# A change to a kernel

A Trainium2 kernel in raw Bass. Each change is traced through the code before it is run; then its result is given, and at the end why.

## The inputs

From the reference program:

~~~python
D_MODEL = 1024
BATCH = 1
SEQ = 512
DEPTH = 1
DEC_BATCH = 1
DEC_SEQ = 64
PAST_LEN = 512
CHUNK = 64
N_META = 16
RET_HEADS = 4
RET_DK = 64
RET_DV = 128
SWA_HEADS = 8
SWA_KV_HEADS = 2
SWA_HD = 64
WINDOW = 128
ROPE_THETA = 10000.0
N_GROUPS = 4
EXPERTS_PER_GROUP = 8
N_EXPERTS = N_GROUPS * EXPERTS_PER_GROUP
TOP_K_IN_GROUP = 2
EXPERT_FF = 256
EPS = 1e-6
NEG_INF = -1e30
RET_Q = RET_HEADS * RET_DK
RET_V = RET_HEADS * RET_DV
SWA_Q = SWA_HEADS * SWA_HD
SWA_KV = SWA_KV_HEADS * SWA_HD
MIX_WIDTH = RET_V + SWA_Q
IN_WIDTH = 2 * RET_Q + 2 * RET_V + SWA_Q + 2 * SWA_KV
SPLIT_POINTS = (RET_Q, 2 * RET_Q, 2 * RET_Q + RET_V, 2 * RET_Q + 2 * RET_V,
                2 * RET_Q + 2 * RET_V + SWA_Q, 2 * RET_Q + 2 * RET_V + SWA_Q + SWA_KV)
kernel_name = "hymba_retention_swa_hmoe_stream_step"
_drawn_inputs = setup_inputs
def setup_inputs(seed: int = 0) -> dict:
    key = jax.random.key(seed)
    ks = jax.random.split(key, 20)
    def nrm(k, shape, scale):
        return jax.random.normal(k, shape, jnp.float32) * scale
    return {
        "x_prompt": nrm(ks[0], (BATCH, SEQ, D_MODEL), 1.0),
        "x_sample": nrm(ks[1], (DEC_BATCH, DEC_SEQ, D_MODEL), 1.0),
        "cache_ret_state": nrm(ks[2], (DEPTH, DEC_BATCH, RET_HEADS, RET_DK, RET_DV), 0.1),
        "cache_swa_k": nrm(ks[3], (DEPTH, DEC_BATCH, WINDOW, SWA_KV_HEADS, SWA_HD), 1.0),
        "cache_swa_v": nrm(ks[4], (DEPTH, DEC_BATCH, WINDOW, SWA_KV_HEADS, SWA_HD), 1.0),
        "meta_tokens": nrm(ks[5], (N_META, D_MODEL), 1.0),
        "norm1_g": 1.0 + nrm(ks[6], (DEPTH, D_MODEL), 0.01),
        "w_in": nrm(ks[7], (DEPTH, D_MODEL, IN_WIDTH), D_MODEL ** -0.5),
        "q_norm_g": 1.0 + nrm(ks[8], (DEPTH, SWA_HD), 0.01),
        "k_norm_g": 1.0 + nrm(ks[9], (DEPTH, SWA_HD), 0.01),
        "ret_norm_g": 1.0 + nrm(ks[10], (DEPTH, RET_V), 0.01),
        "attn_sinks": nrm(ks[11], (DEPTH, SWA_HEADS), 0.5),
        "w_out": nrm(ks[12], (DEPTH, MIX_WIDTH, D_MODEL), MIX_WIDTH ** -0.5),
        "norm2_g": 1.0 + nrm(ks[13], (DEPTH, D_MODEL), 0.01),
        "w_group": nrm(ks[14], (DEPTH, D_MODEL, N_GROUPS), D_MODEL ** -0.5),
        "w_expert": nrm(ks[15], (DEPTH, D_MODEL, N_EXPERTS), D_MODEL ** -0.5),
        "w_gate": nrm(ks[16], (DEPTH, N_EXPERTS, D_MODEL, EXPERT_FF), D_MODEL ** -0.5),
        "w_up": nrm(ks[17], (DEPTH, N_EXPERTS, D_MODEL, EXPERT_FF), D_MODEL ** -0.5),
        "w_down": nrm(ks[18], (DEPTH, N_EXPERTS, EXPERT_FF, D_MODEL), EXPERT_FF ** -0.5),
    }
def setup_inputs(seed=0):
    import zlib
    import numpy as np
    out = dict(_drawn_inputs(seed))
    spreads = {}
    factors = {'norm1_g': 3.028,
     'q_norm_g': 8.0,
     'k_norm_g': 5.223,
     'ret_norm_g': 2.754,
     'attn_sinks': 8.0,
     'norm2_g': 3.124}
    for name, (base, spread) in spreads.items():
        noise = np.random.default_rng([zlib.crc32(name.encode()), seed]).standard_normal(out[name].shape)
        drawn = base * np.exp(spread * noise) if base else spread * noise
        out[name] = __import__('jax').numpy.asarray(drawn.astype(out[name].dtype))
    for name, factor in factors.items():
        out[name] = (out[name] * factor).astype(out[name].dtype)
    return out
~~~

## The kernel

This version passes the check below. Parts that the changes do not touch are left out, as marked.

~~~python
from contextlib import ExitStack
import numpy as np
import concourse.bass as bass
from concourse import mybir
ALU = mybir.AluOpType
ACT = mybir.ActivationFunctionType
F32 = mybir.dt.float32
F32R = mybir.dt.float32r
I32 = mybir.dt.int32
AX_X = mybir.AxisListType.X
P = 128
D = 1024
KD = D // P
SEQ, DEC, NMETA = 512, 64, 16
T_TOK = SEQ + DEC
T_ALL = T_TOK + NMETA
NT = 5
TAIL = 4
CH = 64
PAST = 512
RH, RDK, RDV = 4, 64, 128
QH, HD = 8, 64
# ... lines 23 to 26 left out
T_BOTH = T_TOK + DEC
NG, EPG = 4, 8
NE = NG * EPG
NPAIR = NE // 2
FF = 256
# ... lines 32 to 34 left out
LAST = NPAIR - 1
# ... lines 36 to 38 left out
CAP = 64
LEVELS = T_TOK // CAP
PER_LEVEL = 7
EPS = 1e-6
NEG = -1e30
# ... lines 44 to 49 left out
OUT_K = [4, 5, 6, 7, 0, 1, 2, 3]
ORDER = [TAIL, 0, 1, 2, 3]
UNITS = [(t, g, hh) for t in ORDER for hh in range(2) for g in range(2)]
RUNITS = [(t, par) for t in ORDER for par in range(2)]
# ... lines 54 to 59 stand in the diff
ENTRY = {e: i for i, e in enumerate(ENTRIES)}
def job_of(c, t):
    return NT * c + ORDER.index(t)
def halves():
# ... lines 64 to 71 left out
def plan():
    lots = halves()
    at = {x: n for n, x in enumerate(lots)}
    before = [[] for _ in range(len(lots) + 8)]
    after = [[] for _ in range(len(lots) + 8)]
# ... lines 77 to 141 left out
    for m in reversed(range(len(RUNITS))):
        after[r0 + late[m]].insert(len(after[r0 + late[m]]) if m in (1, 3, 5, 6, 7) else 0, ("rm", m))
    after[r0 + len(RUNITS) + 1].append(("states_out",))
    for n in range(2):
        for i, t in enumerate(ORDER):
            s = done(OUT0 + n, t)
# ... lines 148 to 153 stand in the diff
        if s < len(lots):
            order.append(("job",) + lots[s])
        order += after[s] + behind[s]
    free, held, steps = list(range(SIDES)), {}, []
    aside = {}
# ... lines 159 to 165 stand in the diff
        bank = held.get(key)
        if x[0:2] == ("job", SKV) and x[2] in ORDER[2:]:
            if x[2] not in aside:
                aside[x[2]] = free.pop(0)
# ... lines 170 to 181 left out
def hi_cols(t):
    lo = P * t + (DEC if t == TAIL else 0)
# ... lines 184 to 188 left out
def constants():
    p = np.arange(P)
    at, cols = {}, []
    def put(name, a):
        a = np.asarray(a, np.float32).reshape(P, -1)
        lo = sum(c.shape[1] for c in cols)
        at[name] = (lo, lo + a.shape[1])
# ... lines 196 to 200 left out
    put("slots", np.tile(p // CAP * CAP + 8 * turn + np.where(turn % 2, 7 - engine, engine) + 1, (P, 1)))
# ... lines 202 to 207 left out
    half = HD // 2
# ... lines 209 to 211 left out
    put("cos", np.concatenate([cos, cos], -1).transpose(1, 0, 2))
    put("sin", np.concatenate([-sin, sin], -1).transpose(1, 0, 2))
    gamma = 1.0 - 2.0 ** (-5.0 - np.arange(RH))
    step = np.stack([p, np.where(p < DEC, p, p - DEC)], 0)[..., None] + 1.0
    q_scale = gamma ** step
    k_scale = gamma ** -step * RDK ** -0.5
# ... lines 218 to 224 stand in the diff
    put("zeros", np.zeros((P, D)))
    return np.ascontiguousarray(np.concatenate(cols, 1)), at
def root_steps(eng, step, x, tmp, out=None):
    u, y, a = tmp[:, 0], tmp[:, 1], tmp[:, 2]
    step(eng.tensor_scalar(y.bitcast(I32), x.bitcast(I32), -0.5, float(0x5F1FFFF9), ALU.mult, ALU.add))
# ... lines 230 to 240 left out
def stream_step(nc, consts, x_prompt, x_sample, cache_ret_state, cache_swa_k, cache_swa_v,
# ... lines 242 to 245 left out
    _, at = constants()
# ... lines 247 to 255 left out
    with ExitStack() as ctx:
        def sb(name, shape, dt=F32):
            return ctx.enter_context(nc.sbuf_tensor(name, shape, dt))
# ... lines 259 to 261 left out
        def const(name, rows=P):
            return cst[0:rows, at[name][0]:at[name][1]]
        ident, iota, slots = const("ident"), const("iota"), const("slots")
# ... lines 265 to 268 left out
        with nc.sbuf_tensor("x_units", [P, 2, KD * FF], F32):
            with nc.sbuf_tensor("x_row", [P, 1, D], F32) as x_row:
                pass
        with nc.sbuf_tensor("x_sb", [P, NT, D], F32) as x_sb:
            pass
        with nc.sbuf_tensor("w_moe_x", [P, 2, KD * FF], F32) as w_moe_x:
# ... lines 275 to 287 left out
        small = sb("small", [P, 160])
        counting = sb("counting", [P, 2, P], F32R)
        soft = sb("soft", [P, DEEP, 16])
        neg_sinks = sb("neg_sinks", [P, QH // 2])
        ssq2 = sb("ssq2", [P, 2, NT])
        rstd2 = sb("rstd2", [P, NT])
        ms = sb("ms", [P, NT * QH])
# ... lines 295 to 307 left out
        def sba(name, shape, dt=F32):
# ... lines 309 to 341 left out
        with nc.sbuf_tensor("w_raw", [P, RING, 512], F32) as w_raw:
# ... lines 343 to 347 left out
        xgT = sb("xgT", [P, 2, KD, P])
# ... lines 349 to 351 left out
        logits = sb("logits", [P, NT, NG + NE])
        r4 = sb("r4", [P, NT, NG])
        r4b = sb("r4b", [P, NT, NG])
        oh_g = sb("oh_g", [P, NT, NG])
        with nc.sbuf_tensor("w_router", [P, KD, NG + NE], F32) as w_router:
            pass
        glu_b = sb("glu_b", [P, FF])
        sb("to_slots", [P, 80])
        with nc.sbuf_tensor("units_ahead_oh", [P, OH_UNIT, KD * FF], F32):
            with nc.sbuf_tensor("oh_last", [P, 2, NT, P], F32R) as oh_last:
                pass
        w_moe_a = sb("w_moe_a", [P, UNITS_A, KD * FF])
        with nc.sbuf_tensor("units_ahead", [P, FIN_UNIT - UNITS_A, KD * FF], F32):
            with nc.sbuf_tensor("y_last", [P, 2, 2, D], F32R) as y_last:
                pass
        w_moe_b = sb("w_moe_b", [P, UNITS_B, KD * FF])
        rows = sb("rows", [P, 2, D])
        with nc.sbuf_tensor("row_oh", [P, 2 * NT, P], F32R) as row_oh:
            pass
# ... lines 371 to 376 stand in the diff
            return 2 * m + e if p == 0 else gu_unit(p, e) + m
        def xg(p):
            b = p % XROWS
            return rows[:, b, :] if b < 2 else x_row[:, 0, :] if b == 2 else y_sb[:, b - 3, :]
        over_rows = rows[:, 1, :]
        rides, rides_l = ssq_qk[:, 0:NPAIR], ssq_qk[:, NPAIR:2 * NPAIR]
        def units(i, n):
            i %= NUNIT
# ... lines 385 to 394 stand in the diff
        cand = sb("cand", [P, NT, EPG])
        oh = sb("oh", [P, 2, NT, NE])
        pair_wr = const("cos").rearrange("p (j c) -> p j c", c=2 * NPAIR)
        rank_k, row_k, row_l = small[:, 60:70], small[:, 70:80], small[:, 80:90]
        lvl_a, lvl_b, level0 = small[:, 130:140], small[:, 140:150], small[:, 150:151]
        pair_dst = sb("pair_dst", [P, 2 * NT, 2 * NPAIR], F32R)
# ... lines 401 to 414 left out
        banks = ctx.enter_context(nc.psum_tensor("banks", [P, 8, 512], F32))
        acc2, sideA = banks[:, 0:2, :], banks[:, 2:8, :]
        acc, side = banks[:, 0:NT, :], banks[:, NT:8, :]
        side3 = side[:, 2, :]
        found = acc[:, NT - 1, :]
# ... lines 420 to 427 left out
        half_used = sem("half_used")
# ... lines 429 to 445 left out
        dve_step = sem("dve_step")
# ... lines 447 to 481 left out
        sq2 = sem("sq2")
        rstd2_rdy = sem("rstd2_rdy")
        ms2_rdy = sem("ms2_rdy")
        hn_out = sem("hn_out")
        rows_clear = sem("rows_clear")
# ... lines 487 to 489 left out
        lg_ev = sem("lg_ev")
        r_exp = sem("r_exp")
        r_expd = sem("r_expd")
        m_ready = sem("m_ready")
        rank_ps = sem("rank_ps")
        oh_ready = sem("oh_ready")
        idx_ps = sem("idx_ps")
# ... lines 497 to 557 left out
        nth = {}
# ... lines 559 to 586 left out
        def _(sp):
# ... lines 588 to 637 left out
            sp.wait_ge(acc_done, NT * OUT1)
            sp.dma_start(units(gu_unit(3, 0), 1)[:, 0, :], gate_v[6]).then_inc(gu_in[3], 16)
            sp.wait_ge(half_used, OUT1)
# ... lines 641 to 643 left out
            sp.wait_ge(acc_done, NJ)
# ... lines 645 to 649 left out
            sp.wait_ge(sq2, 2 * NT)
# ... lines 651 to 697 left out
            for t in range(NT):
# ... lines 699 to 701 left out
                else:
                    sp.dma_start(ys, y_tok(t, 0)[0:DEC, :]).then_inc(fin_out, 16)
            sp.wait_ge(fin_out, 16 * NT)
        @block.gpsimd
        def _(pool):
            def alone():
                pool.sem_inc(pool_pass, 1)
# ... lines 709 to 715 left out
            def step(ins):
                ins.then_inc(root_step, 1)
                steps[0] += 1
                pool.wait_ge(root_step, steps[0])
            def low(e, b):
# ... lines 721 to 724 left out
                pool.wait_ge(hi_done, nth["hi", e])
                nc.gpsimd.tensor_tensor(w_lo[:, s, :], w_raw[:, s, :], w_hi[:, s, :].bitcast(F32), ALU.subtract
                                        ).then_inc(split, 1)
            def factors(c, t, b):
# ... lines 729 to 732 left out
                pool.wait_ge(raw_sq_used, nth["sums", c, t])
                step(nc.gpsimd.tensor_scalar(ms[:, 0:n], ssq_qk[:, cols], 1.0 / HD, EPS, ALU.mult, ALU.add))
                root_steps(nc.gpsimd, step, ms[:, 0:n], root[:, :, 0:n], rstd_qk[:, cols])
                pool.sem_inc(qk_root, 1)
            def ret_root(m, b):
# ... lines 738 to 742 left out
                root_steps(nc.gpsimd, step, ms_r[0:R, q, :], root_r[0:R, q])
                pool.sem_inc(root_ready, 1)
            does = {"lo": low, "root": factors, "ro": ret_root, "small_in": small_in}
            for kind, *args in STEPS:
# ... lines 747 to 753 stand in the diff
            y2 = root_steps(nc.gpsimd, step, ms[:, 0:NT], root[:, :, 0:NT])
            nc.gpsimd.tensor_copy(rstd2[:, :], y2).then_inc(rstd2_rdy, 1)
            def gather(p):
# ... lines 757 to 786 left out
            with pool.If(n_most > CAP):
# ... lines 788 to 790 left out
                with pool.Fori(1, LEVELS) as lv:
                    pool.wait_ge(L_idx, lv)
                    alone()
                    with pool.Fori(0, NPAIR) as p:
# ... lines 795 to 809 left out
                                                bounds_check=2 * T_TOK - 1, oob_is_err=False).then_inc(L_out, 16)
                        pool.wait_ge(L_out, it * 16 + 16)
                        pool.sem_inc(L_done, 1)
# ... lines 813 to 819 stand in the diff
            busy = {b: [] for b in range(SIDES)}
            def take(b):
                for s, n in busy[b]:
                    pe.wait_ge(s, n)
            def xT(t, half, b):
                n = nth["xT", t, half]
# ... lines 826 to 830 left out
                xv = x_sb[0:R, t, :].rearrange("p (q k) -> p k q", k=KD)
                take(b)
                for j in range(4):
# ... lines 834 to 839 stand in the diff
                out = c >= OUT0
                R = out_rows(t) if out else rows_of(t)
                width = CHUNKS[c][1] if not out else 512
# ... lines 843 to 855 left out
                if c == OUT0:
                    if half == 0:
                        pe.wait_ge(o_hi, 4 * i + 4)
                        pe.wait_ge(o_lo, 4 * i + 4)
                    else:
# ... lines 861 to 866 stand in the diff
                    cols = slice(256 * (kk % 2), 256 * (kk % 2) + 256) if c == SKV else slice(0, 512)
                    wh, wl = w_hi[:, e % RING, cols], w_lo[:, e % RING, cols]
                    if not out:
                        a_hi, a_lo = xT_hi[half][:, kk % 4, :], xT_lo[half][:, kk % 4, :]
# ... lines 871 to 886 left out
                elif i == NT - 1 and SKV < c:
                    l.then_inc(half_used, 1)
            def kT(t, b):
                R = rows_of(t)
                take(b)
                pe.wait_ge(posted, nth["post", SKV, TAIL if t == TAIL else 0])
# ... lines 893 to 898 left out
            def qT(t, b):
                R = out_rows(t)
                take(b)
                pe.wait_ge(posted, nth["post", SQ, t])
# ... lines 903 to 910 left out
            def rT_(t, b):
                R = rows_of(t)
                take(b)
                pe.wait_ge(posted, nth["post", RQK, t])
# ... lines 915 to 920 left out
            def score(i, b):
# ... lines 922 to 926 left out
                pe.wait_ge(qT_ev, nth["qT", t])
# ... lines 928 to 953 left out
            def value(i, b):
# ... lines 955 to 961 left out
                for c2 in range(2 if t < TAIL else 1):
                    if t == TAIL:
                        lots = [(cache_v[:, gc], 0, P), (sv[0:n, t, gc], 1, n)]
                    else:
                        before = v_shift[:, t, gc] if c2 else (sv[:, t - 1, gc] if t else None)
# ... lines 967 to 981 left out
            def meta_state(par, b):
                take(b)
                pe.wait_ge(acc_free, job_of(RV, TAIL) + 1)
                pe.wait_ge(posted, nth["post", RQK, TAIL])
# ... lines 986 to 990 left out
            def ret_scores(m, b):
# ... lines 992 to 998 left out
                pe.wait_ge(rT_ev, nth["rT", t])
# ... lines 1000 to 1051 left out
            def ret_T(m, b):
# ... lines 1053 to 1061 left out
            def hid_T(n, t, b):
# ... lines 1063 to 1065 left out
                for j in range(4):
                    lo = 512 * n + P * j
# ... lines 1068 to 1070 left out
            def logit(n, t, b):
# ... lines 1072 to 1080 left out
                busy[b] = [(lg_ev, nth["logit", n, t])]
            does = {"xT": xT, "job": job, "kT": kT, "qT": qT, "rT": rT_, "score": score, "pT": probs_T,
                    "value": value, "meta_state": meta_state, "ra": ret_scores, "ro": ret_out, "rm": ret_T,
                    "hT": hid_T, "logit": logit}
# ... lines 1085 to 1108 stand in the diff
                gv = of.rearrange("p (q k) -> p k q", k=KD)
                for k in range(KD):
                    l = nc.tensor.transpose(into[:, k // 4, (k % 4) * P:(k % 4) * P + P], gv[:, k, :], ident)
                return l
# ... lines 1113 to 1174 left out
            find_rows(32, pair_wr, row_oh.bitcast(F32)).then_inc(wr_ps, 1)
# ... lines 1176 to 1216 left out
            with pe.If(n_most > CAP):
                pe.wait_ge(y_ev, NPAIR)
                pe.sem_inc(L_xt, 1)
# ... lines 1220 to 1267 left out
        def _(act):
            af = nc.scalar.activation
            steps = [0]
            def step(ins):
                ins.then_inc(act_step, 1)
                steps[0] += 1
                act.wait_ge(act_step, steps[0])
# ... lines 1275 to 1290 left out
            def row_square(t, b):
# ... lines 1292 to 1298 left out
                af(rqk[0:R, 0:2, :].rearrange("p a n -> p (a n)"), x_sb[0:R, t, :], ACT.Square,
                   accum_out=ssq[0:R, t:t + 1]).then_inc(sq_done, 1)
# ... lines 1301 to 1329 left out
            def squares_of(c, t, b):
# ... lines 1331 to 1334 left out
                else:
                    act.wait_ge(raw_sq_used, nth["sums", c, t] - 1)
                    af(h_sq[0:R, :], sq[0:R, ORDER.index(t) % 2].rearrange("p h g d -> p (h g d)"), ACT.Square
                       ).then_inc(raw_sq, 1)
            def gate_of(t, b):
# ... lines 1340 to 1342 left out
                if both_parts(RG, t):
                    act.wait_ge(raw_sq_used, 2 * NT)
                    af(tail_lo[0:DEC, :], acc2[DEC:2 * DEC, j % 2, :], ACT.Copy, scale=r1_up).then_inc(fold_lo, 1)
                    return
                af(gate[0:R, t, :], acc2[0:R, j % 2, :], ACT.Sigmoid, scale=rstd1[0:R, t:t + 1]).then_inc(gate_z, 1)
            def gate_sum(t, b):
                act.wait_ge(fold_sum, 1)
                af(tail_lo[0:DEC, :], gate[0:DEC, t, :], ACT.Sigmoid).then_inc(gate_z, 1)
# ... lines 1351 to 1369 left out
            def kT(t, b):
                R = rows_of(t)
                act.wait_ge(k_ps, nth["kT", t])
                if t == TAIL:
                    nc.scalar.copy(skT[:, CACHE0:CACHE0 + P], sideA[:, b, P:2 * P])
                nc.scalar.copy(skT[:, P * t:P * t + R], sideA[:, b, 0:R]).then_inc(kT_ev, 1)
            def rT_(t, b):
                R = rows_of(t)
                act.wait_ge(r_ps, nth["rT", t])
# ... lines 1379 to 1381 left out
                nc.scalar.copy(rT[:, i % 2, :, 0:R],
                               sideA[:, b, :].rearrange("p (j n) -> p j n", j=4)[:, :, 0:R]).then_inc(rT_ev, 1)
            def row_factors(t, b):
                act.wait_ge(qk_root, nth["root", SQ, t])
# ... lines 1386 to 1412 left out
            def value(i, b):
# ... lines 1414 to 1416 left out
                nc.scalar.copy(mix_hi[:, 2 * g + hh, P * t:P * t + R], sideA[:, b, 0:R]).then_inc(o_hi, 1)
            def ret_out(m, b):
# ... lines 1419 to 1424 left out
                af(squares[0:R, m % DEEP, :], sideA[0:R, b, 2 * P:], ACT.Square).then_inc(ro_sq, 1)
            def ret_T(m, b):
# ... lines 1427 to 1436 left out
            def square(n, t, b):
                R = out_rows(t)
                act.wait_ge(*evicted(job_of(OUT0 + n, t)))
                act.wait_ge(ssq_clear, 2)
                if nth["square", n, t] > 1:
                    act.wait_ge(sq2, nth["square", n, t] - 1)
# ... lines 1443 to 1449 stand in the diff
                    "states_out": states_out, "square": square}
            for kind, *args in STEPS:
                if kind in does:
# ... lines 1453 to 1455 left out
            af(small[:, 20:25], small[:, 25:30], ACT.Exp).then_inc(r_expd, 1)
            af(small[:, 155:156], ident[:, 0:1], ACT.Sigmoid)
            def pair_exp(p):
                of = wr[:, 0, p:p + 1] if p < LAST else small[:, 157:158]
# ... lines 1460 to 1462 left out
                af(glu_a[:, :], acc[:, p % 2, 0:FF], ACT.Sigmoid, scale=of).then_inc(e_exp, 1)
# ... lines 1464 to 1475 left out
            with act.If(n_most > CAP):
                act.wait_ge(y_out[0], YOUT[0])
                act.wait_ge(y_out[1], YOUT[1])
                act.sem_inc(L_ye, 1)
                act.sem_inc(L_done, 1)
# ... lines 1481 to 1490 left out
        def _(dve):
            tt = nc.vector.tensor_tensor
            ts = nc.vector.tensor_scalar
            stt = nc.vector.scalar_tensor_tensor
            red = nc.vector.tensor_reduce
            steps = [0]
            def step(ins):
                ins.then_inc(dve_step, 1)
                steps[0] += 1
                dve.wait_ge(dve_step, steps[0])
            step(nc.vector.memset(ssq[:, :], 1.0))
            dve.sem_inc(ssq_clear, 1)
            step(nc.vector.memset(ssq_qk[:, :], 1.0))
            step(nc.vector.memset(ssq2[:, :, :], 1.0))
            dve.sem_inc(ssq_clear, 1)
            def lows_done(n):
                return n if n < 8 else n + 2
            def xT_low(n):
# ... lines 1509 to 1511 left out
                tt(xT_lo[half][:, :, P * t:P * t + R], part[:, half, :, 0:R],
                   xT_hi[half][:, :, hi_cols(t)].bitcast(F32), ALU.subtract).then_inc(xt_lo, 1)
# ... lines 1514 to 1527 left out
            def rows_factor(b):
# ... lines 1529 to 1531 left out
                dve.sem_inc(rstd_ready, 1)
                nc.vector.tensor_copy(r1_up, rstd1[0:DEC, TAIL:TAIL + 1]).then_inc(rstd_ready, 1)
            def tables(a, b):
# ... lines 1535 to 1545 left out
                table, by = (rope_gk, 1.0) if a else (rope_gq, HD ** -0.5)
# ... lines 1547 to 1552 left out
            def counts(b):
                lo = at["before"][0]
# ... lines 1555 to 1671 left out
            def norm(i, b):
# ... lines 1673 to 1678 left out
                tt(p, p, v[:, 12:12 + nc2].unsqueeze(2).to_broadcast([P, nc2, KEYS]), ALU.mult).then_inc(s_prob, 1)
            def value(i, b):
# ... lines 1681 to 1683 left out
                tok = slice(P * t, P * t + R)
                lo = mix_lo[:, 2 * g + hh, tok] if t < TAIL else mix_hi[:, 2 * g + hh, T_TOK:T_BOTH]
                tt(lo, sideA[:, b, 0:R], mix_hi[:, 2 * g + hh, tok].bitcast(F32), ALU.subtract).then_inc(o_lo, 1)
# ... lines 1687 to 1694 left out
            def ret_scores(m, b):
# ... lines 1696 to 1699 left out
                tt(ret_aT[0:R, m % DEEP, :, 0:R], sideA[0:R, b, 0:2 * P].rearrange("p (j n) -> p j n", j=2)[:, :, 0:R],
                   causal[0:R, 0:R].unsqueeze(1).to_broadcast([R, 2, R]), ALU.mult).then_inc(ra_ev, 1)
            def ret_out(m, b):
# ... lines 1703 to 1709 left out
                tmp = h_b[hs, 0:2 * RDV].rearrange("p (i v) -> p i v", i=2)
# ... lines 1711 to 1716 left out
                ts(ms_r[0:R, q, :], ssq[0:R, 0:2], 1.0 / RDV, EPS, ALU.mult, ALU.add).then_inc(ms_ready, 1)
            def gate_of(t, b):
                R = rows_of(t)
                j = job_of(RG, t)
                if both_parts(RG, t):
                    dve.wait_ge(fold_lo, 2)
                    stt(out=gate[0:DEC, t, :], in0=acc2[0:DEC, j % 2, :], scalar=rstd1[0:DEC, t:t + 1],
                        in1=tail_lo[0:DEC, :], op0=ALU.mult, op1=ALU.add).then_inc(fold_sum, 1)
                    return
                dve.wait_ge(gate_z, ORDER.index(t) + 1)
                stt(out=gate[0:R, t, :], in0=acc2[0:R, j % 2, :], scalar=rstd1[0:R, t:t + 1], in1=gate[0:R, t, :],
                    op0=ALU.mult, op1=ALU.mult).then_inc(gate_ev, 1)
            def gate_sum(t, b):
                dve.wait_ge(gate_z, 1)
                tt(gate[0:DEC, t, :], gate[0:DEC, t, :], tail_lo[0:DEC, :], ALU.mult).then_inc(gate_ev, 1)
            def ret_norm(m, b):
# ... lines 1733 to 1735 left out
                dve.wait_ge(gate_ev, ORDER.index(t) + 1)
# ... lines 1737 to 1746 left out
            def ret_T(m, b):
# ... lines 1748 to 1753 left out
                tt(part_r[:, q, :, 0:R], sideA[:, b, 0:2 * P].rearrange("p (j n) -> p j n", j=2)[:, :, 0:R],
                   retgT[:, par:4:2].unsqueeze(2).to_broadcast([P, 2, R]), ALU.mult).then_inc(rm_part, 1)
                dve.wait_ge(rm_hi, m + 1)
                dst = (slice(None), slice(par, 4, 2), slice(P * t, P * t + R))
                lo = xT_lo_a[dst] if t < TAIL else xT_hi_a[:, par:4:2, T_TOK:T_BOTH]
                tt(lo, part_r[:, q, :, 0:R], xT_hi_a[dst].bitcast(F32), ALU.subtract).then_inc(rm_lo, 1)
# ... lines 1760 to 1777 left out
            def hid_T(n, t, b):
# ... lines 1779 to 1783 left out
                tt(hnT[:, q % DEEP, :, 0:R], sideA[:, b, :].rearrange("p (j n) -> p j n", j=4)[:, :, 0:R],
                   g2_both[:, 1, 4 * n:4 * n + 4].unsqueeze(2).to_broadcast([P, 4, R]), ALU.mult
                   ).then_inc(hT_ev, 1)
            def logit(n, t, b):
                R = out_rows(t)
# ... lines 1789 to 1845 stand in the diff
            step(tt(o2_sum, o2[:, :, :, 0], o2[:, :, :, 1], ALU.add))
# ... lines 1847 to 1867 stand in the diff
                return ts(idx[:, :], found[:, 0:2 * NPAIR], FAR, None, ALU.add)
            def to_wr():
                return nc.vector.tensor_copy(wr[:, :, :].rearrange("p c a -> p (c a)"), found[:, 32:32 + 2 * NPAIR])
            dve.wait_ge(idx_ps, 1)
# ... lines 1872 to 1875 left out
            def rows_in(p, at=side):
# ... lines 1877 to 1880 left out
                tt(xgT[:, u], at[:, 0:2, :].rearrange("p b (j n) -> p (b j) n", j=4),
                   g2T.unsqueeze(2).to_broadcast([P, KD, P]), ALU.mult).then_inc(xg_ev, 1)
# ... lines 1883 to 1885 left out
            dve.sem_inc(r_exp, 1)
# ... lines 1887 to 1897 left out
            dve.sem_inc(wr_ready, 1)
# ... lines 1899 to 1901 left out
            dve.sem_inc(slots_ready, 1)
# ... lines 1903 to 1916 left out
            def act_in(p):
# ... lines 1918 to 1920 left out
                of = wr[:, :, p] if p < LAST else small[:, 157:159]
                glu_steps(p % 2, p, [of[:, c:c + 1] for c in range(2)]).then_inc(e_act, 1)
# ... lines 1923 to 1931 left out
            dve.sem_inc(wr_ev, 1)
            dve.wait_ge(xg_half, 1)
            for half in range(2):
# ... lines 1935 to 1937 left out
                tt(xgT[:, 0, ks], side[:, half, :].rearrange("p (j n) -> p j n", j=4),
                   g2T[:, ks].unsqueeze(2).to_broadcast([P, 4, P]), ALU.mult).then_inc(xg_ev if half else xg_half_ev, 1)
# ... lines 1940 to 1961 left out
            def lows(q):
                of = xg(LAST - 1 + q)
# ... lines 1964 to 1979 left out
            with dve.If(n_most > CAP):
                for u in range(2):
                    dve.wait_ge(y_out[u], YOUT[u])
                with dve.Fori(1, LEVELS) as lv:
# ... lines 1984 to 1992 left out
                    dve.sem_inc(L_oh, 1)
# ... lines 1994 to 1998 left out
                    with dve.Fori(0, NPAIR) as p:
                        it = (lv - 1) * NPAIR + p
                        dve.wait_ge(L_xt, it + 2)
                        tt(xgT[:, 0], side[:, 0:2, :].rearrange("p b (j n) -> p (b j) n", j=4),
                           g2T.unsqueeze(2).to_broadcast([P, KD, P]), ALU.mult).then_inc(L_xe, 1)
# ... lines 2004 to 2022 left out
            lows(1)
            sums_in(0)
            sums_in(1)
# ... lines 2026 to 2032 stand in the diff
        "w_in", "q_norm_g", "k_norm_g", "ret_norm_g", "attn_sinks", "w_out", "norm2_g", "w_group",
        "w_gate", "w_up", "w_down"]
_OUTS = [(1, SEQ, D), (1, DEC, D), (1, 1, RH, RDK, RDV), (1, 1, WINDOW, 2, HD), (1, 1, WINDOW, 2, HD),
         (1, 1, RH, RDK, RDV), (1, 1, WINDOW, 2, HD), (1, 1, WINDOW, 2, HD)]
def kernel(**inputs):
# ... lines 2038 to 2042 left out
    table, _ = constants()
    arrays, args = {"in_consts_dram": table}, []
    args.append(nc.dram_tensor("in_consts_dram", table.shape, _mybir.dt.float32, kind="ExternalInput").ap())
    for name in _INS:
# ... lines 2047 to 2055 left out
        args.append(nc.dram_tensor(f"in_{name}_dram", a.shape, _mybir.dt.from_np(a.dtype), kind="ExternalInput").ap())
    for i, shape in enumerate(_OUTS):
        args.append(nc.dram_tensor(f"out_{i}_dram", shape, _mybir.dt.float32, kind="ExternalOutput").ap())
# ... lines 2059 to 2061 left out
~~~

## The check

Each version is built for the chip and then run in the instruction-level simulator with its race detector on. The run must end, and the outputs must be finite and agree with the reference within bounds. A version can fail by a data race, a semaphore race, a deadlock, NaN or inf, wrong values, a read of memory that it has not written, or a refusal by the build. The simulator fills memory that was never written with NaN and refuses most reads of bytes that still belong to an earlier tile.

## Change 1, to the kernel above

~~~diff
--- before.py
+++ after.py
@@ -54,6 +54,8 @@
 OUT0 = len(CHUNKS)
 OUT1 = OUT0 + 1
 NJ = NT * (OUT0 + 2)
+AHEAD = 3
+RANK_BANK = 5
 SIDES = 6
 DEEP = 3
 ENTRIES = [(SKV, q) for q in range(4)] + [(c, k) for c in range(1, OUT0 + 2) for k in range(KD)]
@@ -148,6 +150,11 @@
             after[s].append(("square", n, t))
             after[s + 1].append(("hT", n, t))
             after[s + 2].append(("logit", n, t))
+    last = at[OUT1, ORDER[-1], 0]
+    after[last - 1].append(("choose",))
+    before[last + 1].append(("rank_in",))
+    after[last + 1].append(("rows_picked",))
+    after[last + 2].append(("rows_placed",))
     order = []
     for s in range(len(before)):
         order += before[s]
@@ -159,7 +166,11 @@
     last = {"xT": "xT", "kT": "kT", "qT": "qT", "rT": "rT", "meta_state": "meta_state", "score": "value", "ra": "rm",
             "hT": "logit"}
     unit = {"score": "u", "norm": "u", "pT": "u", "value": "u", "ra": "r", "ro": "r", "rn": "r", "rm": "r"}
+    ranked = False
     for x in order:
+        if x[0] == "choose":
+            ranked = True
+            free.remove(RANK_BANK)
         kind, key = x[0], (unit.get(x[0], "h" if x[0] in ("hT", "logit") else x[0]),) + x[1:]
         if kind in last:
             held[key] = free.pop(0)
@@ -218,7 +229,7 @@
     put("ret_scale", np.concatenate([q_scale, k_scale], -1).transpose(1, 0, 2))
     head = 2 * np.arange(2)[None, :] + (p[:, None] >= 64)
     put("decay", np.stack([gamma[head] ** n for n in (P, DEC, NMETA)], 1))
-    tok = np.arange(NT)[None, :] * P + p[:, None]
+    tok = np.asarray(ORDER)[None, :] * P + p[:, None]
     dest = np.stack([np.stack([tok, tok + T_TOK * k], -1) for k in range(2)], 1) - FAR
     put("dest", dest)
     put("pair_row1", np.tile(np.arange(NE) % 2 * CAP + 1, (P, 1)))
@@ -371,6 +382,8 @@
         y_sb = sb("y_sb", [P, 2, D])
         actv = sb("actv", [P, FF])
         actT = sb("actT", [P, 2, P])
+        scratch = y_sb[:, 1, 2 * NT * P - D:]
+        ahead_sum = sb("ahead_sum", [P, NE], F32R)
         def gu_unit(p, e):
             return max(6 * p - 2, 0) + 2 * e
         def gu_at(p, e, m):
@@ -385,10 +398,6 @@
             return w_moe_a[:, i:i + n, :] if i < UNITS_A else w_moe_b[:, i - UNITS_A:i - UNITS_A + n, :]
         def dn_at(p, e):
             return w_moe_x[:, e, :] if p == 0 else units(6 * p + 2 + e, 1)[:, 0, :]
-        r32 = glu_b[:, 0:NT * NE].rearrange("p (t g e) -> p t g e", t=NT, g=NG)
-        rank1 = actv[:, 0:NT * NE].rearrange("p (t e) -> p t e", t=NT)
-        oh_e = actT[:, :, :].rearrange("p a n -> p (a n)")[:, 0:2 * NT * EPG].rearrange(
-            "p (k t e) -> p k t e", k=2, t=NT)
         chosen = sb("chosen", [P, NT + 1, NE], F32R)
         el = sb("el", [P, NT, EPG])
         el2 = sb("el2", [P, NT, EPG])
@@ -747,7 +756,7 @@
                 if kind in does:
                     does[kind](*args)
             pool.wait_ge(acc_done, NJ)
-            for n, of in enumerate((y_sb[:, 1, 2 * NT * P - D:], x_row[DEC:, 0, :], rows[:, :, :])):
+            for n, of in enumerate((x_row[DEC:, 0, :], rows[:, :, :])):
                 nc.gpsimd.memset(of, 0.0).then_inc(rows_clear, 1)
                 pool.wait_ge(rows_clear, n + 1)
             pool.wait_ge(ms2_rdy, 1)
@@ -813,7 +822,7 @@
             for t in (2, 3):
                 pool.wait_ge(yg_in[t], yg_all[t])
                 nc.gpsimd.tensor_tensor(y_tok(t, 0), y_tok(t, 0), y_tok(t, 1), ALU.add).then_inc(rows_clear, 1)
-                pool.wait_ge(rows_clear, 2 + t)
+                pool.wait_ge(rows_clear, 1 + t)
         @block.tensor
         def _(pe):
             mm = nc.tensor.matmul
@@ -834,6 +843,15 @@
                     l = nc.tensor.transpose(sideA[:, b, j * P:j * P + R], xv[:, 4 * half + j, :], ident[0:R, 0:R])
                 l.then_inc(xt_ps, 1)
                 busy[b] = [(xt_part, n)]
+            def ranks_ahead():
+                pe.wait_ge(m_ready, 1)
+                take(RANK_BANK)
+                mm(side3[:, 0:NE * AHEAD], counting[:, 0, :], chosen[:, 0:AHEAD, :].rearrange("p t e -> p (t e)"),
+                   start=True, stop=False)
+                for s in range(1, AHEAD):
+                    l = mm(side3[:, NE * s:NE * AHEAD], counting[:, 1, :],
+                           chosen[:, 0:AHEAD - s, :].rearrange("p t e -> p (t e)"), start=False, stop=(s == AHEAD - 1))
+                l.then_inc(rank_ps, 1)
             def job(c, t, half, b):
                 i = ORDER.index(t)
                 j = NT * c + i
@@ -861,6 +879,8 @@
                         pe.wait_ge(rm_hi, 2 * i + 2)
                         pe.wait_ge(rm_lo, 2 * i + 2)
                 for kk in range(4 * half, 4 * half + 4):
+                    if j == NJ - 1 and kk == KD - 1:
+                        ranks_ahead()
                     e = ENTRY[c, kk // 2 if c == SKV else kk]
                     if i == 0:
                         pe.wait_ge(split, nth["lo", e])
@@ -1085,24 +1105,33 @@
             for kind, *args in STEPS:
                 if kind in does:
                     does[kind](*args)
-            pe.wait_ge(m_ready, 1)
+            def find_row(c, table, oh_rows, j, start, stop):
+                return mm(found[:, c:c + 2 * NPAIR], oh_rows[:, j, :], table[:, j, :], start=start, stop=stop)
+            def find_rows(c, table, oh_rows):
+                for j in range(2 * NT):
+                    l = find_row(c, table, oh_rows, j, j == 0, j == 2 * NT - 1)
+                return l
+            pe.wait_ge(m_ready, 2)
             for b in range(SIDES):
                 take(b)
-            mm(side3[:, 0:NE * (NT + 1)], counting[:, 0, :], chosen[:, :, :].rearrange("p t e -> p (t e)"),
+            mm(side3[:, NE * AHEAD:NE * (NT + 1)], counting[:, 0, :], chosen[:, AHEAD:, :].rearrange("p t e -> p (t e)"),
                start=True, stop=False)
-            for s in range(1, NT + 1):
-                l = mm(side3[:, NE * s:NE * (NT + 1)], counting[:, 1, :],
-                       chosen[:, 0:NT + 1 - s, :].rearrange("p t e -> p (t e)"), start=False, stop=(s == NT))
+            mm(side3[:, NE * AHEAD:NE * (NT + 1)].rearrange("p (t e) -> p t e", e=NE), counting[:, 1, :],
+               ahead_sum[:, :].unsqueeze(1).to_broadcast([P, NT + 1 - AHEAD, NE]), start=False, stop=False)
+            for s in range(1, NT + 1 - AHEAD):
+                l = mm(side3[:, NE * (AHEAD + s):NE * (NT + 1)], counting[:, 1, :],
+                       chosen[:, AHEAD:NT + 1 - s, :].rearrange("p t e -> p (t e)"), start=False, stop=(s == NT - AHEAD))
             l.then_inc(rank_ps, 1)
-            def find_rows(c, table, oh_rows, half=None):
-                for j in range(2 * NT):
-                    if half is not None and j % NT == 0:
-                        pe.wait_ge(half, j // NT + 1)
-                    l = mm(found[:, c:c + 2 * NPAIR], oh_rows[:, j, :], table[:, j, :], start=(j == 0),
-                           stop=(j == 2 * NT - 1))
-                return l
+            pe.wait_ge(oh_ready, 2)
+            for k in range(2):
+                for i in range(AHEAD):
+                    find_row(0, pair_dst, row_oh, NT * k + i, k == 0 and i == 0, False)
+            pe.wait_ge(oh_ready, 3)
+            for k in range(2):
+                for i in range(AHEAD, NT):
+                    l = find_row(0, pair_dst, row_oh, NT * k + i, False, k == 1 and i == NT - 1)
+            l.then_inc(idx_ps, 1)
             pe.wait_ge(x2_add, 2 * NT)
-            find_rows(0, pair_dst, row_oh, oh_ready).then_inc(idx_ps, 1)
             for _ in range(9):
                 mm(acc[:, 1, :], counting[:, 0, :], row_oh[:, 0:4, :].rearrange("p j n -> p (j n)"), start=True, stop=True)
             def rows_T(of, into=side):
@@ -1443,7 +1472,7 @@
                 if n:
                     act.dma_start(hn_d[P * t:P * t + R, :], x_sb[0:R, t, :]).then_inc(hn_out, 16)
                 af(xsq[0:R, :], x_sb[0:R, t, 512 * n:512 * n + 512], ACT.Square,
-                   accum_out=ssq2[0:R, n, t:t + 1]).then_inc(sq2, 1)
+                   accum_out=ssq2[0:R, n, ORDER.index(t):ORDER.index(t) + 1]).then_inc(sq2, 1)
             does = {"hi": high, "rq": row_factors, "xT": xT, "xsq": row_square, "cache_in": cache_in, "evict": evict, "sums": squares_of, "gate": gate_of, "gate2": gate_sum, "meta_v": meta_v,
                     "kv_out": keys_out, "kT": kT, "rT": rT_,
                     "score": score, "pT": probs_T, "value": value, "ro": ret_out, "rm": ret_T,
@@ -1789,57 +1818,102 @@
                 if n == 0 and t == ORDER[0]:
                     step(nc.vector.memset(logits[:, :, :], 0.0))
                 dve.wait_ge(lg_ps, nth["logit", n, t])
-                ps = sideA[0:R, b, 0:NG + NE]
+                i, ps = ORDER.index(t), sideA[0:R, b, 0:NG + NE]
                 if n == 0:
-                    nc.vector.tensor_copy(logits[0:R, t, :], ps).then_inc(lg_ev, 1)
+                    nc.vector.tensor_copy(logits[0:R, i, :], ps).then_inc(lg_ev, 1)
                 else:
-                    tt(logits[0:R, t, :], logits[0:R, t, :], ps, ALU.add).then_inc(lg_ev, 1)
+                    tt(logits[0:R, i, :], logits[0:R, i, :], ps, ALU.add).then_inc(lg_ev, 1)
+            def choose_of(lo, n, r32, cand, el, el2, oh_e):
+                of = slice(lo, lo + n)
+                gl, groups = logits[:, of, 0:NG], oh_g[:, of, :]
+                def col(c):
+                    return small[:, c + lo:c + lo + n]
+                def wide(ap, w):
+                    return ap.unsqueeze(2).to_broadcast([P, n, w])
+                def iota_n(w):
+                    return small[:, 100:100 + w].unsqueeze(1).to_broadcast([P, n, w])
+                def lowest(out, c, w):
+                    step(red(col(120), c, AX_X, ALU.min))
+                    step(tt(out, c, wide(col(120), w), ALU.is_equal))
+                step(red(col(30), gl, AX_X, ALU.max))
+                step(tt(r4[:, of, :], gl, wide(col(30), NG), ALU.subtract))
+                step(stt(out=cand[:, :, 0:NG], in0=r4[:, of, :], scalar=0.0, in1=iota_n(NG), op0=ALU.is_equal, op1=ALU.mult))
+                lowest(groups, cand[:, :, 0:NG], NG)
+                e4 = logits[:, of, NG:].rearrange("p t (g e) -> p t g e", g=NG)
+                step(tt(r32, e4, groups.unsqueeze(3).to_broadcast([P, n, NG, EPG]), ALU.mult))
+                step(red(el, r32.rearrange("p t g e -> p t e g"), AX_X, ALU.add))
+                step(red(col(35), el, AX_X, ALU.max))
+                step(tt(el, el, wide(col(35), EPG), ALU.subtract))
+                step(stt(out=cand, in0=el, scalar=0.0, in1=iota_n(EPG), op0=ALU.is_equal, op1=ALU.mult))
+                lowest(oh_e[:, 0], cand, EPG)
+                step(stt(out=el2, in0=oh_e[:, 0], scalar=NEG, in1=el, op0=ALU.mult, op1=ALU.add))
+                step(red(col(40), el2, AX_X, ALU.max))
+                step(tt(cand, el2, wide(col(40), EPG), ALU.is_equal))
+                step(tt(cand, cand, iota_n(EPG), ALU.mult))
+                lowest(oh_e[:, 1], cand, EPG)
+                if lo == 0:
+                    dve.wait_ge(half_used, OUT1)
+                    step(nc.vector.memset(chosen[:, AHEAD:, :].bitcast(F32), 0.0))
+                for k in range(2):
+                    step(tt(oh[:, k, of].rearrange("p t (g e) -> p t g e", g=NG),
+                            oh_e[:, k].unsqueeze(2).to_broadcast([P, n, NG, EPG]),
+                            groups.unsqueeze(3).to_broadcast([P, n, NG, EPG]), ALU.mult))
+                if lo == 0:
+                    step(nc.vector.memset(oh[DEC:, :, 0, :], 0.0))
+                step(tt(chosen[:, of, :], oh[:, 0, of], oh[:, 1, of], ALU.add))
+                if lo == 0:
+                    two, by_tile = scratch[:, 504:504 + NE], [chosen[:, i, :].bitcast(F32) for i in range(AHEAD)]
+                    step(tt(two, by_tile[0], by_tile[1], ALU.add))
+                    step(tt(ahead_sum[:, :], two, by_tile[2], ALU.add))
+                dve.sem_inc(m_ready, 1)
+            def rank_of(lo, n, rank1):
+                ranks = side3[:, NE * lo:NE * (lo + n)].rearrange("p (t e) -> p t e", t=n)
+                step(tt(rank1, ranks, const("pair_row1").unsqueeze(1).to_broadcast([P, n, NE]), ALU.add))
+                step(stt(out=rank1, in0=ranks, scalar=float(CAP), in1=rank1, op0=ALU.is_lt, op1=ALU.mult))
+            def rows_by_kind(lo, n):
+                return row_l[:, :].rearrange("p (k t) -> p k t", k=2)[:, :, lo:lo + n]
+            def pick_of(lo, n, rank1, tmp):
+                step(tt(tmp, oh[:, :, lo:lo + n, :], rank1.unsqueeze(1).to_broadcast([P, 2, n, NE]), ALU.mult))
+                step(red(rows_by_kind(lo, n), tmp, AX_X, ALU.add))
+            def place_of(lo, n):
+                return tt(row_oh[:, :, :].rearrange("p (k t) s -> p k t s", k=2)[:, :, lo:lo + n, :],
+                          slots.unsqueeze(1).unsqueeze(1).to_broadcast([P, 2, n, P]),
+                          rows_by_kind(lo, n).unsqueeze(3).to_broadcast([P, 2, n, P]), ALU.is_equal)
+            def lot(lo, *shape):
+                n = int(np.prod(shape))
+                of = scratch[:, lo:lo + n]
+                if len(shape) == 2:
+                    return of.rearrange("p (a b) -> p a b", a=shape[0])
+                return of.rearrange("p (a b c) -> p a b c", a=shape[0], b=shape[1])
+            ahead_rank, ahead_tmp = lot(216, AHEAD, NE), lot(312, 2, AHEAD, NE)
+            def choose(b):
+                dve.wait_ge(lg_ev, nth["logit", 1, ORDER[AHEAD - 1]])
+                choose_of(0, AHEAD, lot(0, AHEAD, NG, EPG), lot(96, AHEAD, EPG), lot(120, AHEAD, EPG), lot(144, AHEAD, EPG),
+                          lot(168, 2, AHEAD, EPG))
+            def rank_in(b):
+                dve.wait_ge(rank_ps, 1)
+                rank_of(0, AHEAD, ahead_rank)
+            def rows_picked(b):
+                pick_of(0, AHEAD, ahead_rank, ahead_tmp)
+            def rows_placed(b):
+                place_of(0, AHEAD).then_inc(oh_ready, 1)
             does = {"xT": xT, "xT_end": xT_end, "tail_low": tail_low, "rstd1": rows_factor, "tables": tables, "counts": counts, "root": key_factors, "evict": evict, "sums": sums, "post": post,
                     "gate": gate_of, "gate2": gate_sum, "meta_own": meta_own, "qT": qT, "score": score, "norm": norm,
                     "value": value, "meta_state": meta_state, "ra": ret_scores, "ro": ret_out,
-                    "rn": ret_norm, "rm": ret_T, "hT": hid_T, "logit": logit}
+                    "rn": ret_norm, "rm": ret_T, "hT": hid_T, "logit": logit, "choose": choose, "rank_in": rank_in,
+                    "rows_picked": rows_picked, "rows_placed": rows_placed}
             for kind, *args in STEPS:
                 if kind in does:
                     does[kind](*args)
-            dve.wait_ge(sq2, 2 * NT)
-            step(tt(ms[:, 0:NT], ssq2[:, 0, :], ssq2[:, 1, :], ALU.add))
-            step(ts(ms[:, 0:NT], ms[:, 0:NT], 1.0 / D, EPS, ALU.mult, ALU.add))
-            dve.sem_inc(ms2_rdy, 1)
             dve.wait_ge(lg_ev, 2 * NT)
-            gl = logits[:, :, 0:NG]
-            col = lambda lo: small[:, lo:lo + NT]
-            def wide(ap, n):
-                return ap.unsqueeze(2).to_broadcast([P, NT, n])
-            def iota_n(n):
-                return small[:, 100:100 + n].unsqueeze(1).to_broadcast([P, NT, n])
-            def lowest(oh_out, n):
-                c = cand[:, :, 0:n]
-                step(red(col(120), c, AX_X, ALU.min))
-                step(tt(oh_out, c, wide(col(120), n), ALU.is_equal))
-            step(red(col(30), gl, AX_X, ALU.max))
-            step(tt(r4[:, :, :], gl, wide(col(30), NG), ALU.subtract))
-            step(stt(out=cand[:, :, 0:NG], in0=r4[:, :, :], scalar=0.0, in1=iota_n(NG), op0=ALU.is_equal, op1=ALU.mult))
-            lowest(oh_g[:, :, :], NG)
-            e4 = logits[:, :, NG:].rearrange("p t (g e) -> p t g e", g=NG)
-            step(tt(r32[:, :, :, :], e4, oh_g[:, :, :].unsqueeze(3).to_broadcast([P, NT, NG, EPG]), ALU.mult))
-            step(red(el[:, :, :], r32[:, :, :, :].rearrange("p t g e -> p t e g"), AX_X, ALU.add))
-            step(red(col(35), el[:, :, :], AX_X, ALU.max))
-            step(tt(el[:, :, :], el[:, :, :], wide(col(35), EPG), ALU.subtract))
-            step(stt(out=cand[:, :, :], in0=el[:, :, :], scalar=0.0, in1=iota_n(EPG), op0=ALU.is_equal, op1=ALU.mult))
-            lowest(oh_e[:, 0], EPG)
-            step(stt(out=el2[:, :, :], in0=oh_e[:, 0], scalar=NEG, in1=el[:, :, :], op0=ALU.mult, op1=ALU.add))
-            step(red(col(40), el2[:, :, :], AX_X, ALU.max))
-            step(tt(cand[:, :, :], el2[:, :, :], wide(col(40), EPG), ALU.is_equal))
-            step(tt(cand[:, :, :], cand[:, :, :], iota_n(EPG), ALU.mult))
-            lowest(oh_e[:, 1], EPG)
-            for k in range(2):
-                step(tt(oh[:, k].rearrange("p t (g e) -> p t g e", g=NG),
-                        oh_e[:, k].unsqueeze(2).to_broadcast([P, NT, NG, EPG]),
-                        oh_g[:, :, :].unsqueeze(3).to_broadcast([P, NT, NG, EPG]), ALU.mult))
-            step(nc.vector.memset(oh[DEC:, :, TAIL, :], 0.0))
-            step(nc.vector.memset(chosen[:, NT, :].bitcast(F32), 0.0))
-            step(tt(chosen[:, 0:NT, :], oh[:, 0], oh[:, 1], ALU.add))
-            dve.sem_inc(m_ready, 1)
+            n = NT - AHEAD
+            choose_of(AHEAD, n, glu_b[:, 0:n * NE].rearrange("p (t g e) -> p t g e", t=n, g=NG), cand[:, 0:n, :],
+                      el[:, 0:n, :], el2[:, 0:n, :],
+                      actT[:, :, :].rearrange("p a n -> p (a n)")[:, 0:2 * n * EPG].rearrange("p (k t e) -> p k t e", k=2, t=n))
+            def col(lo):
+                return small[:, lo:lo + NT]
+            def wide(ap, w):
+                return ap.unsqueeze(2).to_broadcast([P, NT, w])
             o2 = oh[:, :, :, :].rearrange("p k t (a b) -> p (k t) a b", b=2)
             o2_sum = pair_sum.rearrange("p (j a) -> p j a", a=NPAIR)
             by_kind = [P, 2 * NT, 2, NPAIR]
@@ -1847,21 +1921,22 @@
             step(tt(pair_dst[:, :, :].rearrange("p j (c a) -> p j c a", c=2),
                     o2_sum.unsqueeze(2).to_broadcast(by_kind),
                     const("dest").rearrange("p (j c) -> p j c", c=2).unsqueeze(3).to_broadcast(by_kind), ALU.mult))
+            dve.sem_inc(oh_ready, 1)
             def pick(dst, values, tmp):
                 step(tt(tmp, oh[:, :, :, :], values.unsqueeze(1).to_broadcast([P, 2, NT, NE]), ALU.mult))
                 step(red(dst, tmp.rearrange("p k t e -> p (k t) e"), AX_X, ALU.add))
             ps_rank = side3[:, 0:NE * NT].rearrange("p (t e) -> p t e", t=NT)
             row1 = const("pair_row1").unsqueeze(1).to_broadcast([P, NT, NE])
             pick_tmp = xsq[:, 0:2 * NT * NE].rearrange("p (k t e) -> p k t e", k=2, t=NT)
-            dve.wait_ge(rank_ps, 1)
-            step(tt(rank1[:, :, :], ps_rank, row1, ALU.add))
-            step(stt(out=rank1.rearrange("p t e -> p (t e)"), in0=side3[:, 0:NE * NT], scalar=float(CAP),
-                     in1=rank1.rearrange("p t e -> p (t e)"), op0=ALU.is_lt, op1=ALU.mult))
-            pick(row_l[:, :], rank1[:, :, :], pick_tmp)
-            for h in range(2):
-                tt(row_oh[:, NT * h:NT * h + NT, :], slots.unsqueeze(1).to_broadcast([P, NT, P]),
-                   row_l[:, NT * h:NT * h + NT].unsqueeze(2).to_broadcast([P, NT, P]), ALU.is_equal
-                   ).then_inc(oh_ready, 1)
+            dve.wait_ge(rank_ps, 2)
+            last_rank = actv[:, 0:n * NE].rearrange("p (t e) -> p t e", t=n)
+            rank_of(AHEAD, n, last_rank)
+            pick_of(AHEAD, n, last_rank, pick_tmp[:, :, 0:n, :])
+            place_of(AHEAD, n).then_inc(oh_ready, 1)
+            dve.wait_ge(sq2, 2 * NT)
+            step(tt(ms[:, 0:NT], ssq2[:, 0, :], ssq2[:, 1, :], ALU.add))
+            step(ts(ms[:, 0:NT], ms[:, 0:NT], 1.0 / D, EPS, ALU.mult, ALU.add))
+            dve.sem_inc(ms2_rdy, 1)
             step(red(most[:, :], side3[:, NE * NT:NE * NT + NE], AX_X, ALU.max))
             step(nc.vector.tensor_copy(most_i[:, :], most[:, :]))
             def rows_to_idx():
@@ -2026,7 +2101,7 @@
             for i in (2, 3):
                 if i == 3:
                     row_in(4)
-                dve.wait_ge(rows_clear, 2 + i)
+                dve.wait_ge(rows_clear, 1 + i)
                 sums_in(i)
             sums_in(4)
 _INS = ["x_prompt", "x_sample", "cache_ret_state", "cache_swa_k", "cache_swa_v", "meta_tokens", "norm1_g",
~~~

### Trace

1. The diff, in order.
- Constants AHEAD=3 and RANK_BANK=5. `plan` gains choose, rank_in, rows_picked and rows_placed, and takes side bank 5 off `free`.
- "dest" is put in ORDER order.
- `scratch` = `y_sb[:, 1, 256:]` and `ahead_sum` are new; the views `r32`, `rank1` and `oh_e` go.
- Pool drops the memset of that y_sb part, and the `rows_clear` counts fall by one.
- PE gains `ranks_ahead` inside the last job, and the rank and row finding is split.
- ACT's `ssq2` column becomes ORDER.index(t).
- DVE: `logits` by position, selection in lots of 3 and 2, and the `sq2` wait with the `ms` steps moved after the second pick.

2. Does the static plan hold? `last` is half 0 of the last OUT1 tile. If halves run tile by tile (those lines are left out), the slots are (t2,0), (t2,1), (t3,0), (t3,1), last, last+1. The logit of ORDER[2] is then in `after[last-1]`, ahead of the appended choose. At that point hT/logit of that tile has returned its bank, so 5 can be in `free`. The release lines are left out; nothing printed shows 5 held.

3. Can PE and DVE block each other? DVE choose waits `lg_ev`, then `half_used` >= OUT1, which PE gives in the last tile's half 0. PE reaches `ranks_ahead` only at kk=7 in half 1, waiting `m_ready` 1. DVE gives it after choose, with nothing from half 1 needed. DVE `rank_in` then waits `rank_ps` 1, which comes from PE inside that same half. `take(RANK_BANK)` waits for drains placed earlier. No cycle appears.

4. Which banks? `side3` is banks[7], and sideA[5] is also banks[7], so RANK_BANK agrees. First group: columns 0:96; s=1 adds lots 0:2 at 32:96; s=2 adds lot 0 at 64:96, stop at 2. Second group: 96:192 starts, `ahead_sum` is added to its three blocks, s=1 goes to 128:192, s=2 to 160:192, with stop at s == 2. By the Trainium skill's PSUM page, a first matmul clears bits over the bank, not data, so ranks at 0:96 stay. The first group was complete. The acc2 group open around it is in another bank.

5. Can the second group collide with DVE reading bank 7? `rank_of(0, ...)` is made of `step` calls, each waited for. `m_ready` 2 follows them on DVE, and PE waits for 2. This closes.

6. Semaphore `oh_ready`: placed-ahead rows give 1, the `sem_inc` after `pair_dst` gives 2, and the last rows give 3. All come from DVE in its own order; PE uses lot 0:3 after 2 and lot 3:5 after 3. Row indices are NT*k+i: 0,1,2,5,6,7, then 3,4,8,9, all ten. Start is at the first and stop at the last. Correct.

7. Are values kept under the new tile order? Logits, `ssq2`, `oh`, `chosen` and "dest" all use position; TAIL is position 0, and `oh[DEC:, :, 0, :]` is cleared in the first lot before the sum. Columns 30+lo, 35+lo, 40+lo and 120+lo stay within five each. `chosen[:, 3:, :]` is cleared, then 3:5 overwritten, leaving block 5 zero. Ranks change only which tokens are counted first, which is consistent downstream as far as printed.

8. Scratch sizes: r32 0:96, cand 96:120, el 120:144, el2 144:168, oh_e 168:216, rank 216:312, tmp 312:504, two 504:536. The view has 768 columns. The lots do not overlap.

9. Does the removed memset matter? It had cleared y_sb[:,1,256:1024]; scratch writes only 256:792 now. `xg` returns `y_sb[:, 1, :]` for b=4, and out-of-range rows of a gather keep old contents. Columns 792:1024 then rest on whatever earlier tensor, if any, lay there. The allocations at 295 to 351 are left out, so it stays open: a possible NaN, not a shown one.

10. Which waits went with the moved `sq2` block? Before the change, DVE ran `dve.wait_ge(sq2, 2 * NT)` ahead of everything, including `pick(row_l[:, :], rank1[:, :, :], pick_tmp)`. `pick_tmp` is `xsq[:, 0:2 * NT * NE]`, columns 0:320 of xsq. ACT's `square` writes `af(xsq[0:R, :], ...)` over those columns and increments `sq2`.
Now `pick_of(AHEAD, n, last_rank, pick_tmp[:, :, 0:n, :])` comes first, and `dve.wait_ge(sq2, 2 * NT)` comes three lines later. With n=2 it writes, per k, 64 columns: 0:64 and 160:224 of xsq, on all partitions.

11. Does another wait cover the tenth square? DVE passes `lg_ev` 2*NT, its own increments. Those rest on `lg_ps` from PE, which rests on hT work evicted by DVE. It then passes `rank_ps` 2 from PE, which waited `m_ready` 2 (DVE) and `take(b)`, whose logit entry is `lg_ev`, DVE again. `square` itself waits on `evicted(...)`, `ssq_clear` and `sq2`; its own increment is on `sq2`. The printed ACT kinds placed after the last square feed none of these waits. PE's `x2_add` wait comes after the first index matmuls and concerns the eviction, not the square. Hence no printed wait orders ACT's last write of xsq before DVE's write. The engines run independently, by the Trainium skill's architecture overview.

12. Is it only unordered in timing? The square is queued right after the job's eviction, while DVE first does hT, logit and a choice, so the values would usually survive. The race detector looks for ordering rather than luck. The earlier lot uses `ahead_tmp` in scratch, so the conflict is with the second pick alone. An unseen wait in DVE's `hid_T` could close it, but none is printed.

13. Other accesses: `last_rank` in actv, glu_b and actT are written after all logits. `ahead_sum` is written after the `half_used` wait and read after `m_ready` 2. `rows_clear` now ends its memsets at 2, and the sums wait 3, 4 for t=2, 3, while DVE waits 1+i = 3, 4. The counts agree.

14. Weighing: the moved `sq2` wait leaves xsq written by ACT and DVE with no order, on every schedule as a matter of dependence, and it is met before any gather. The uncleared y_sb columns come later and rest on left-out allocations. The forecast is a data race on xsq.

Verdict before the run: it fails with a data race (chance of passing: 27 in 100).

### Result

The version failed with a data race.

~~~text
RaceCondition: Single-core race (core 0)
WRITE(xgT) without proper synchronization with prior op WRITE(xgT) which is Activation instruction #304, but this WRITE is only synchronized with Activation instructions through #301.
Prior Instruction I-4385 : ACT Activation out=[dt.float32@xgT_set+1536:[[2048, 64], [1, 512]], dt.float32@ssq2_set+5:[[10, 64], [1, 1]]] in=[dt.float32@x_sb_set+4608:[[5120, 64], [1, 512]], 0, 1, 0] func=ActivationFunctionType.Square  update:S[sq2]++1
Current Instruction I-5617 : DVE TensorTensor wait:S[dve_step]>=273 out=[dt.float32@xgT_set+1536:[[2048, 128], [160, 2], [1, 64]]] in=[dt.float32@oh_set+96:[[320, 128], [160, 2], [1, 64]], dt.float32@actv_set:[[256, 128], [0, 2], [1, 64]]] op=AluOpType.mult  update:S[dve_step]++1
~~~

## Trying a fix

Steps 10 and 11 found it: instruction #304 is ACT's Square into xsq (`xgT_set+1536`), I-5617 DVE's second pick, synchronized only through #301. The `sq2` wait must precede `pick_of`. Step 9's columns lost their clearing in the same change.

~~~diff
--- before.py
+++ after.py
@@ -757,5 +757,5 @@
                     does[kind](*args)
             pool.wait_ge(acc_done, NJ)
-            for n, of in enumerate((x_row[DEC:, 0, :], rows[:, :, :])):
+            for n, of in enumerate((scratch[:, 504 + NE:], x_row[DEC:, 0, :], rows[:, :, :])):
                 nc.gpsimd.memset(of, 0.0).then_inc(rows_clear, 1)
                 pool.wait_ge(rows_clear, n + 1)
@@ -823,5 +823,5 @@
                 pool.wait_ge(yg_in[t], yg_all[t])
                 nc.gpsimd.tensor_tensor(y_tok(t, 0), y_tok(t, 0), y_tok(t, 1), ALU.add).then_inc(rows_clear, 1)
-                pool.wait_ge(rows_clear, 1 + t)
+                pool.wait_ge(rows_clear, 2 + t)
         @block.tensor
         def _(pe):
@@ -1932,7 +1932,7 @@
             last_rank = actv[:, 0:n * NE].rearrange("p (t e) -> p t e", t=n)
             rank_of(AHEAD, n, last_rank)
+            dve.wait_ge(sq2, 2 * NT)
             pick_of(AHEAD, n, last_rank, pick_tmp[:, :, 0:n, :])
             place_of(AHEAD, n).then_inc(oh_ready, 1)
-            dve.wait_ge(sq2, 2 * NT)
             step(tt(ms[:, 0:NT], ssq2[:, 0, :], ssq2[:, 1, :], ALU.add))
             step(ts(ms[:, 0:NT], ms[:, 0:NT], 1.0 / D, EPS, ALU.mult, ALU.add))
@@ -2102,5 +2102,5 @@
                 if i == 3:
                     row_in(4)
-                dve.wait_ge(rows_clear, 1 + i)
+                dve.wait_ge(rows_clear, 2 + i)
                 sums_in(i)
             sums_in(4)
~~~

All ten squares are counted before DVE writes xsq, and none of them needs the second pick, so no cycle arises. Pool clears only scratch columns 536:768, which no lot uses, at the point where it cleared them before the change. Three memsets put the later `rows_clear` waits at 4 and 5 on both engines. The remaining risk is a later race in the new schedule that this stop hid. Chance of passing: 77 in 100.

The patched version passed the check.

The pass confirms that the moved wait cures the race; the patched version was not run on a chip. It gives up the overlap of the second pick and placement with late squares. The memset hunk rests on left-out lines, so the pass does not prove it needed. It restores part of the clearing that the change dropped.

## Why change 1 failed

The Trainium skill's architecture overview says that engines synchronize only through semaphores and calls unsynced access to the same memory a real hazard. Before the change, `dve.wait_ge(sq2, 2 * NT)` stood ahead of the whole selection and so protected `pick_tmp`. On a chip, a square landing between the multiply and the `red` would corrupt `row_l`; no run shows how likely that is.

The trace in hindsight. The forecast was right, by the real cause: steps 10 and 11 name the moved `sq2` wait and the columns of `xsq`. One slip, in step 10: "comes three lines later". The wait is two lines after `pick_of`, with only `place_of` between. Step 11 argued from the tenth square; the message names an earlier one, the TAIL square of n = 1, unordered too. Step 12's doubt about an unseen wait in `hid_T` is settled: none covers it. Step 2 (bank 5 free) rested on left-out lines; the patched version keeps that bank and passes. Step 9 (uncleared `y_sb` columns, "a possible NaN") is not tested by the patched version, since it clears them.

To carry over. When a wait moves later together with the reads it plainly serves, list every buffer its producer reads or writes, scratch outputs such as `xsq` included, and check that something else orders each conflicting access that now runs before the wait.
